# A change to a kernel

A Trainium2 kernel in raw Bass. Each change is traced through the code before it is run; then its result is given, and at the end why.

## The inputs

From the reference program:

~~~python
D_MODEL = 1024
BATCH = 1
SEQ = 256
DEPTH = 2
RET_HEAD_DIM = 128
RET_WIDTH = D_MODEL // 2
RET_HEADS = RET_WIDTH // RET_HEAD_DIM
HGRN_HEAD_DIM = 128
HGRN_WIDTH = D_MODEL - RET_WIDTH
HGRN_HEADS = HGRN_WIDTH // HGRN_HEAD_DIM
MIX_WIDTH = RET_WIDTH + HGRN_WIDTH
IN_WIDTHS = [RET_WIDTH] * 4 + [HGRN_WIDTH] * 5
IN_COLS = sum(IN_WIDTHS)
RET_CHUNK = 128
HGRN_CHUNK = 64
ROPE_BASE = 10000.0
N_EXPERTS = 16
CAPACITY_FACTOR = 2
EXPERT_FF = 1024
NORM_EPS = 1e-6
GRID_W = 64
CTX_LEN = 256
N_MIXERS = 2
N_POOL_GROUPS = 4
POOL_WINDOWS = (2, 4, 8, 16)
POOL_GROUP_DIM = D_MODEL // N_POOL_GROUPS
HEAD_DIM = 128
N_Q_HEADS = D_MODEL // HEAD_DIM
N_KV_HEADS = 2
Q_PER_KV = N_Q_HEADS // N_KV_HEADS
QKV_DIM = (N_Q_HEADS + 2 * N_KV_HEADS) * HEAD_DIM
ROPE_THETA = 10000.0
Q_BLOCK = 128
D_FF = 4 * D_MODEL
N_MOD = 6
EPS = 1e-6
N_POOL_LAYERS = (DEPTH + 1) // 2
N_ATTN_LAYERS = DEPTH // 2
_drawn_inputs = setup_inputs
def setup_inputs(seed=0):
    out = dict(first_inputs(seed))
    for name, value in second_inputs(seed + 1).items():
        if name != "x":
            out[name + "_2"] = value
    return out
def setup_inputs(seed=0):
    import zlib
    import numpy as np
    out = dict(_drawn_inputs(seed))
    spreads = {}
    factors = {'ret_norm_g': 3.622,
     'hgrn_norm_g': 3.33,
     'lower_bounds': 7.72,
     'norm2_g': 2.814,
     'final_norm_g': 2.946,
     'g_mix_pre_2': 3.313,
     'g_mlp_post_2': 2.847,
     'g_q_2': 8.0,
     'g_k_2': 8.0,
     'g_mix_post_2': 5.041,
     'pool_scale_2': 2.768}
    for name, (base, spread) in spreads.items():
        noise = np.random.default_rng([zlib.crc32(name.encode()), seed]).standard_normal(out[name].shape)
        drawn = base * np.exp(spread * noise) if base else spread * noise
        out[name] = __import__('jax').numpy.asarray(drawn.astype(out[name].dtype))
    for name, factor in factors.items():
        out[name] = (out[name] * factor).astype(out[name].dtype)
    return out
~~~

## The kernel

This version passes the check below. Parts that the changes do not touch are left out, as marked.

~~~python
import itertools
from contextlib import ExitStack
import numpy as np
import concourse.bass as bass
from concourse import mybir
ALU = mybir.AluOpType
ACT = mybir.ActivationFunctionType
F32 = mybir.dt.float32
F32R = mybir.dt.float32r
BF16 = mybir.dt.bfloat16
U8 = mybir.dt.uint8
U32 = mybir.dt.uint32
AX = mybir.AxisListType
P = 128
D = 1024
KC = D // P
S = 256
NT = S // P
DEPTH = 2
H4 = 4
# ... lines 21 to 35 left out
LEVELS = (1, 2, 4, 8, 16, 32, 64)
# ... lines 37 to 51 left out
RQ, RK, RV, RG, HQ, HFF, HFB, HI, HG = range(9)
ADA = "ada"
def mixer_items():
    return [RQ, RK, HFF, HFB, HQ, RV, ADA, HI, ADA, ADA, RG, ADA, ADA, HG, ADA]
ADA_EARLY, ADA_ALL = mixer_items().count(ADA), 12
ADA_LATE = range(ADA_EARLY, ADA_ALL)
GROUP = 4
# ... lines 59 to 65 left out
SPLIT = [n for n, kind in enumerate(mixer_items()) if kind != ADA]
# ... lines 67 to 70 left out
def build_program(nc, x, cols, w_in, w_out, w_router, w_gate, w_up, w_down, final_g, ctx_x, w_ada,
                  w_pool, pool_scale, w_qkv, g_qk, w_o, w_mlp_in, w_mlp_out, consts, masks,
# ... lines 73 to 76 left out
    def place(name, shape, dtype=F32, where=None):
        size = int(np.prod(shape[1:])) * (1 if dtype == U8 else 2 if dtype == BF16 else 4)
        offset = at[0] if where is None else here[where]
        here[name] = offset
        if where is None:
            at[0] += (size + 31) // 32 * 32
        return nc.alloc_sbuf_tensor_at(name, list(shape), dtype, offset=offset)
# ... lines 84 to 91 left out
    lb = place("lower_bound", [P, 3, DEPTH, H4])
    eps = place("eps", [P, 1])
    ssq = place("ssq", [P, 4])
# ... lines 95 to 101 stand in the diff
    xs = place("xs", [P, NT, D])
    xT = place("xT", [P, KC, S])
    r_at = at[0]
    rot = place("rot", [P, 2, NT, W4])
    RS_ = place("ret_scores", [P, NT, H4, S], where="rot")
    ret_v = place("ret_v", [P, NT, W4])
    ret_gate = place("ret_gate", [P, NT, W4])
# ... lines 109 to 120 stand in the diff
    ada_s = place("ada_rows", [P, 512])
    rstat = place("ret_stat", [P, 3, NT, H4])
    sq = place("square", [P, NT, W4], where="qdec")
    save = at[0]
    at[0] = r_at
    wr = place("router_sb", [P, KC, NEXP])
# ... lines 127 to 152 left out
    chid = place("ctx_hid", [P, 4, S], where="ctx_rows")
    ckk = place("ctx_k", [P, NT, NKV * P], where="ctx_band")
    at[0] = here["ctx_band"] + NT * NKV * P * 4
    cksq = place("ctx_k_square", [P, NT, NKV * P])
    cdg = place("ctx_diag", [P, KC, P], where="ctx_band")
    at[0] = here["ctx_band"] + KC * P * 4
    crow = place("ctx_gate_row", [P, D])
    gfin = place("final_g_row", [P, D], where="ctx_gate_row")
    cdiffT = place("ctx_diffT", [P, KC, S], where="xT")
    cxT = place("ctx_xT", [P, KC, S], where="xT")
# ... lines 163 to 218 left out
    def S_(name):
        if name not in sems:
            sems[name] = es.enter_context(nc.semaphore(name))
        return sems[name]
# ... lines 223 to 268 left out
    def wait_landed(pe, name):
        slot, _, value = items[name]
# ... lines 271 to 277 left out
    def take(pe, name, bank, readers=1):
        if frees[bank]:
            pe.wait_ge(bank_free[bank], frees[bank])
        frees[bank] += readers
        read_by[name] = (bank_free[bank], frees[bank])
        where_is[name] = (bank, None, None)
        return psum[bank]
    def fill(ins, name):
        bank = where_is[name][0]
        filled[bank] += 1
        where_is[name] = (bank, bank_full[bank], filled[bank])
        ins.then_inc(bank_full[bank], 1)
# ... lines 290 to 292 left out
    def full(eng, name):
        bank, sem, value = where_is[name]
        eng.wait_ge(sem, value)
        return psum[bank]
    def freed(eng, name):
        eng.wait_ge(*read_by[name])
    def free(ins, name):
        ins.then_inc(bank_free[where_is[name][0]], 1)
    def split_item(l, j):
        return items[("mix", l, SPLIT[j]) if j < len(SPLIT) else ("w_out", l, j - len(SPLIT))]
    def split_half(l, j, half):
        slot, part = split_item(l, j)[0], slice(half * SLOT // 2, (half + 1) * SLOT // 2)
        return (ring[:, slot, part], w_high[:, (SPLITS * l + j) % 2, part],
                w_low[:, slot, part])
    class InTurn:
        def __init__(self, eng, step_name):
            self.eng, self.step, self.mine, self.totals = eng, S_(step_name), None, {}
        def __call__(self, op):
            def run(*args, **kw):
                assert self.mine != "none", "the instruction before signals nothing"
# ... lines 313 to 317 left out
        def then_inc(self, sem, n, value=None):
            self.ins.then_inc(sem, n)
            self.totals[id(sem)] = self.totals.get(id(sem), 0) + n
            self.mine = (sem, value or self.totals[id(sem)])
        def tick(self, _=None):
            self.then_inc(self.step, 1)
        def free(self, _, name):
            self.then_inc(read_by[name][0], 1, read_by[name][1])
    def low_item(subtract, eng, l, j):
        by, halves = (("split_by_pool", POOL_HALVES) if eng is nc.gpsimd
                      else ("split_by_vector", VECTOR_HALVES))
        for half in range(2):
            if (j, half) not in halves:
                continue
# ... lines 332 to 334 left out
    def low_chunks(subtract, b):
        part = slice(2 * b, 2 * b + 2)
        high = xs_high[:, :, part, :].bitcast(F32).rearrange("p t c n -> p c t n")
# ... lines 338 to 344 stand in the diff
    block = es.enter_context(nc.Block())
    @block.tensor
    def _(pe):
        mm, turn = nc.tensor.matmul, nc.tensor.transpose
        turned = [None]
        def transposes(tag, src, ready, first=4):
            for t in range(NT):
                ready(t)
                for b in range(4):
                    bank = (first + b) % 8
                    ps = take(pe, (tag, b), bank) if t == 0 else psum[bank]
# ... lines 356 to 358 left out
                    if t == NT - 1:
                        fill(ins, (tag, b))
# ... lines 361 to 371 left out
        def product(ps, left, right, first, last):
            (lh, ll), (rh, rl) = left, right
            mm(ps, lh, rh, start=first, stop=False, skip_group_check=True)
            mm(ps, lh, rl, start=False, stop=False, skip_group_check=True)
            return mm(ps, ll, rh, start=False, stop=last, skip_group_check=True)
        def ada_item(layer, l_item, n, tag):
# ... lines 378 to 380 left out
            ps = take(pe, tag, 6)
            for k in range(2):
                for g in range(4):
                    ins = mm(ps[32 * g:32 * g + 32, :], cT[:, 2 * g + k, :], w[:, 2 * g + k, :],
                             start=k == 0, stop=k == 1)
            fill_and_release(ins, tag, l_item)
        def ada_columns(layer, n, tag):
            freed(pe, ("ada", layer, n))
            ps = take(pe, tag, 7)
            for j in range(4):
                ins = mm(ps[:, 2 * j:2 * j + 2], ada_s[:, j * P:(j + 1) * P], K("sel"),
                         start=True, stop=True)
            fill(ins, tag)
        pe.wait_ge(S_("consts"), 16)
        pe.wait_ge(S_("ones_ready"), 1)
        for l in range(DEPTH):
# ... lines 397 to 428 left out
            def project_rows(n, kind, t):
# ... lines 430 to 435 left out
                else:
                    fill(ins, name)
            def project_features(n, kind):
                it = ("mix", l, n)
                wh, wl = split_parts(SPLIT.index(n))
                for pair in range(2):
                    name = ("proj", l, kind, pair)
                    ps = take_proj(name)
                    for head in (2 * pair, 2 * pair + 1):
                        part = slice(head * P, (head + 1) * P)
                        for c in range(KC):
                            wait_split(SPLIT.index(n), c)
# ... lines 448 to 453 left out
                    else:
                        fill(ins, name)
            def turn_ret(i):
                pe.wait_ge(S_("rot_ready"), (2 * l + i) * NT + NT)
                for pair in range(2):
                    name = ("retT", l, i, pair)
                    ps = take(pe, name, 4 + 2 * i + pair)
# ... lines 461 to 465 left out
                    fill(ins, name)
            def ret_scores():
                for i in range(2):
                    for pair in range(2):
                        freed(pe, ("retT", l, i, pair))
                for head in range(H4):
                    name = ("ret_s", l, head)
                    ps = take(pe, name, 4 + head)
                    for t in range(NT):
                        ins = mm(ps[:, t * S:(t + 1) * S], retT[:, 1, head, t * P:(t + 1) * P],
                                 retT[:, 0, head, :], start=True, stop=True)
                    fill(ins, name)
            def hgrn_same():
# ... lines 479 to 481 left out
                for t in range(2):
                    name = ("same", l, t)
                    ps = take(pe, name, 4 + t)
                    for j in range(H4):
                        head, tile = (4 * t + j) // 2, j % 2
                        part = slice(tile * P, (tile + 1) * P)
# ... lines 488 to 510 stand in the diff
                for t in range(NT):
                    freed(pe, ("proj", l, RV, t))
                for t in range(NT):
                    name = ("ret_o", l, t)
                    ps = take_proj(name)
                    for head in range(H4):
                        part = slice(head * P, (head + 1) * P)
                        for j in range(NT):
                            ins = mm(ps[:, part], RS_[:, j, head, t * P:(t + 1) * P],
# ... lines 520 to 527 stand in the diff
                    name = ("hgrn_o", l, t)
                    ps = take_proj(name)
                    for head in range(H4):
                        part = slice(head * P, (head + 1) * P)
                        mm(ps[:, part], AD[:, 2 * head + t, :], hg_v[:, t, part],
                           start=True, stop=False)
# ... lines 534 to 545 stand in the diff
                        ada_columns(l, pending[0], ("ada_c", l, pending.pop()))
                    ada_item(l, ("mix", l, n), ada_n[0], ("ada", l, ada_n[0]))
                    pending.append(ada_n[0])
                    ada_n[0] += 1
                elif kind in (HQ, HFF, HFB):
                    project_features(n, kind)
                    if kind == HFF:
                        turn_ret(0)
                    elif kind == HFB:
                        turn_ret(1)
                    else:
                        ret_scores()
                        hgrn_same()
                else:
# ... lines 560 to 568 stand in the diff
            def late_ada(n):
                if n == ADA_LATE[0]:
                    ada_columns(l, n - 1, ("ada_c", l, n - 1))
                else:
                    late_columns(n - 1)
                ada_item(l, ("late", l, n), n, ("ada", l, n))
            def late_columns(n):
                name = ("ada_c", l, "late")
                freed(pe, ("ada", l, n))
                if n == ADA_LATE[0]:
                    late_bank[0] = take(pe, name, 7)
                for j in range(4):
                    at_ = 8 * (n - ADA_EARLY) + 2 * j
                    ins = mm(late_bank[0][:, at_:at_ + 2], ada_s[:, j * P:(j + 1) * P], K("sel"),
                             start=True, stop=True)
                if n == ADA_LATE[-1]:
                    fill(ins, name)
# ... lines 586 to 589 left out
            for t in range(NT):
                for n in range(2):
                    it = ("w_out", l, n)
                    name = ("w_out", l, n, t)
                    ins = rows_times(take(pe, name, 2 * n + t), t, len(SPLIT) + n,
# ... lines 595 to 597 left out
                    else:
                        fill(ins, name)
# ... lines 600 to 604 left out
            ps = take(pe, name, 4)
            pe.wait_ge(S_("router_landed"), 16 * (l + 1))
            for t in range(NT):
                for c in range(KC):
                    ins = mm(ps[:, t * NEXP:(t + 1) * NEXP], xT[:, c, t * P:(t + 1) * P],
                             wr[:, c, :], start=c == 0, stop=c == KC - 1)
            fill(ins, name)
# ... lines 612 to 614 left out
            ps = take(pe, name, 5)
            for t in range(NT):
                ins = turn(ps[0:NEXP, t * P:(t + 1) * P], aff[:, t, :], ident)
            fill(ins, name)
            for i in range(2):
                pe.wait_ge(S_("spread_ready"), 2 * l + i + 1)
                name = ("spread", l, i)
                ps = take(pe, name, (4, 0)[i])
                ins = mm(ps[:, :], ones[0:NEXP, :], spread[:, i, :, :].rearrange("e a b -> e (a b)"),
# ... lines 624 to 637 left out
            def turn_gates(g, half):
# ... lines 639 to 642 left out
                for k in range(2):
                    first = (GROUP - 2 * half - k) % GROUP
# ... lines 645 to 881 left out
        def mlp(l):
            T, tiles = S, NT
            first = [items[("mlp", l, n)][0] for n in range(4)]
# ... lines 885 to 989 left out
        ps = take(pe, "kT", 4)
# ... lines 991 to 1054 left out
    def _(act):
        turn = InTurn(act, "act_step")
        raw = nc.scalar.activation
        f, step, free = turn(raw), turn.tick, turn.free
        seen = {}
        def expect(name, k=1):
            seen[name] = seen.get(name, 0) + k
            act.wait_ge(S_(name), seen[name])
# ... lines 1063 to 1079 left out
        def high_chunks(tag, gain):
            for b in (1, 3):
                ps = full(act, (tag, b))
                for c in (2 * b, 2 * b + 1):
                    at_ = (c % 2) * S
                    step(f(xT[:, c, :], ps[:, at_:at_ + S], ACT.Identity, scale=gain(c)))
                    ins = f(xs_high[:, :, c, :],
                            ps[:, at_:at_ + S].rearrange("p (t n) -> p t n", t=NT),
                            ACT.Identity, scale=gain(c))
# ... lines 1089 to 1091 left out
        def high_item(l, j):
            slot, _, value = split_item(l, j)
            before = split_item(l, j - 2)[1] + 1 if j >= 2 else items[("mix", l, 0)][1]
            if before:
                act.wait_ge(weights_used, before)
            act.wait_ge(landed[slot], value)
            for half in range(2):
                whole, high, _ = split_half(l, j, half)
# ... lines 1100 to 1102 left out
        act.dma_start(AD[:, :, :].rearrange("p a b -> p (a b)")[:, 0:len(LEVELS) * P],
                      masks).then_inc(S_("masks"), 16)
        act.wait_ge(S_("ones_ready"), 1)
        act.wait_ge(S_("cols"), 16)
        def exp_and_silu():
            expect("lower_shifted")
            f(lb[:, 2, :, :], lb[:, 2, :, :], ACT.Exp).then_inc(S_("lower_exp"), 1)
            for i, name in enumerate(("c", "c_ctx")):
# ... lines 1111 to 1119 left out
        for l in range(DEPTH):
            for t in range(NT):
                norm_stats(1, lambda _, t=t: x_tile_ready(l)(t), lambda _, t=t: h[:, t, :],
                           lambda _, t=t: xs[:, t, :], first=t)
# ... lines 1124 to 1130 left out
            for d, kind in enumerate((HFF, HFB)):
                if (l, d) == (1, 0):
                    act.wait_ge(S_("ctx_saved"), 32)
                for pair in range(2):
                    name = ("proj", l, kind, pair)
# ... lines 1136 to 1148 stand in the diff
                    if head < H4 - 1:
                        step(ins)
                ins.then_inc(S_("forget_ready"), 1)
                for pair in range(2):
                    name = ("retT", l, d, pair)
                    ps = full(act, name)
                    free(f(retT[:, d, 2 * pair:2 * pair + 2, :],
                           ps[:, :].rearrange("p (a t) -> p a t", a=2), ACT.Copy), name)
            for pair in range(2):
                name = ("proj", l, HQ, pair)
                ps = full(act, name)
                free(f(hq[:, 2 * pair:2 * pair + 2, :],
# ... lines 1161 to 1163 left out
            for t in range(2):
                name = ("same", l, t)
                ps = full(act, name)
# ... lines 1167 to 1173 stand in the diff
                    ps = full(act, name)
                    free(f(ada_s[:, :], ps[:, :], ACT.Copy), name)
                    ada_n += 1
                elif kind in where:
                    for t in range(NT):
                        name = ("proj", l, kind, t)
# ... lines 1180 to 1193 stand in the diff
                    high_item(l, SPLITS - 2)
                if kind == HG:
                    for t in range(NT):
# ... lines 1197 to 1206 left out
                    expect("ret_sum_ready")
# ... lines 1208 to 1220 left out
            for t in range(NT):
                norm_stats(1, lambda _, t=t: out_ready(t), lambda _, t=t: h[:, t, :],
                           lambda _, t=t: xs[:, t, :], first=t)
            ada_row(ADA_LATE[0])
            odd_chunks(("x2", l), lambda c: xT[:, c, :], lambda c: C("norm2_g", KC * l + c))
            expect("router_max_ready")
# ... lines 1227 to 1327 left out
        def pre_norm(first, tiles=NT):
            norm_stats(tiles, next_rows, lambda t: x4[:, first + t, :],
                       lambda t: xs2[:, first + t, :], first=first)
        def post_norm(first, tiles=NT, ready=lambda t: expect("ys_ready")):
# ... lines 1332 to 1348 left out
        def mlp(l):
# ... lines 1350 to 1359 left out
            def blocks(i, last):
# ... lines 1361 to 1456 left out
    def _(dve):
        turn = InTurn(dve, "dve_step")
        tick, step, free = turn.tick, turn.tick, turn.free
        v = nc.vector
        tt, ts, stt = turn(v.tensor_tensor), turn(v.tensor_scalar), turn(v.scalar_tensor_tensor)
        copy, reciprocal, reduce = turn(v.tensor_copy), turn(v.reciprocal), turn(v.tensor_reduce)
        memset, top8, top8_at = turn(v.memset), turn(v.max), turn(v.max_index)
        replace, copy_where = turn(v.match_replace), turn(v.copy_predicated)
        seen = {}
        def expect(name, k=1):
            seen[name] = seen.get(name, 0) + k
            dve.wait_ge(S_(name), seen[name])
        def normalise(tiles, src, out, signal, first=0):
            expect("std_ready")
            step(reciprocal(rinv[:, first:first + tiles], std[:, first:first + tiles]))
            for t in range(tiles):
                ts(out(t), src(t), rinv[:, first + t:first + t + 1], None,
# ... lines 1474 to 1478 left out
        def even_chunks(tag, out, gain, shift=None):
            for b in (0, 2):
                ps = full(dve, (tag, b))
                for c in (2 * b, 2 * b + 1):
# ... lines 1483 to 1488 left out
                    if c % 2 == 0:
                        tick(ins)
                free(ins, (tag, b))
        def split_chunks(tag, gain):
            for b in (0, 1, 2, 3) if tag[0] == "mix" else (0, 2):
                if b % 2 == 0:
                    ps = full(dve, (tag, b))
                    for c in (2 * b, 2 * b + 1):
                        at_ = (c % 2) * S
                        tick(ts(xT[:, c, :], ps[:, at_:at_ + S], gain(c), None, ALU.mult))
# ... lines 1499 to 1501 left out
                        if c % 2 == 0:
                            tick(ins)
# ... lines 1504 to 1507 left out
        def lower_bounds():
# ... lines 1509 to 1511 left out
            tt(lb[:, 2, :, :], low, lb[:, 0, 0:1, :].broadcast_to([P, DEPTH, H4]),
               ALU.subtract).then_inc(S_("lower_shifted"), 1)
            expect("lower_exp")
            step(tt(lb[:, 0, 0, :], lb[:, 2, 0, :], lb[:, 2, 1, :], ALU.add))
            step(reciprocal(lb[:, 0, 1, :], lb[:, 0, 0, :]))
            step(tt(lb[:, 1, :, :], lb[:, 2, :, :], lb[:, 0, 1:2, :].broadcast_to([P, DEPTH, H4]),
                    ALU.mult))
            step(tt(lb[:, 0, 1, :], lb[:, 1, 0, :], lb[:, 1, 1, :], ALU.add))
            tick(tt(lb[:, 0, 0, :], lb[:, 1, 0, :], lb[:, 1, 0, :], ALU.subtract))
            step(tt(lb[:, 0, 1, :], lb[:, 0, 1, :], lb[:, 1, 0, :], ALU.subtract))
            step(ts(lb[:, 1, :, :], lb[:, 0, :, :], -1.0, 1.0, ALU.mult, ALU.add))
# ... lines 1523 to 1529 stand in the diff
        for l in range(DEPTH):
            for t in range(NT):
                normalise(1, lambda _: h[:, t, :], lambda _: xs[:, t, :], "xs_ready", first=t)
# ... lines 1533 to 1542 left out
            for i, kind in enumerate((RQ, RK)):
                for t in range(NT):
                    name = ("proj", l, kind, t)
# ... lines 1546 to 1548 left out
                    tick(tt(rope_t[:, 0, :].rearrange("p (h d) -> p h d", h=H4), rows_,
                            cos[:, t, :].unsqueeze(1).broadcast_to([P, H4, P]), ALU.mult))
                    for b in range(2):
                        ins = tt(rope_t[:, 1, :].rearrange("p (h b d) -> p h b d", h=H4, b=2)
                                 [:, :, b, :], halves[:, :, 1 - b, :],
                                 sin[:, t, b, :].unsqueeze(1).broadcast_to([P, H4, 64]), ALU.mult)
                        if b == 0:
                            tick(ins)
# ... lines 1557 to 1561 left out
            expect("forget_ready", 2)
            tt(hx[:, 0, :, :], hk[:, 0, :, :], hk[:, 1, :, :],
               ALU.add).then_inc(S_("k_sum_ready"), 1)
            decay = K("decay").rearrange("p (h c) -> p h c", h=H4)
            for head in range(H4):
                name = ("ret_s", l, head)
                ps = full(dve, name)
# ... lines 1569 to 1627 stand in the diff
                bias = C("b_ada", NMOD * KC * l + 4 * n, 4)
                free(tt(mods[:, l, 4 * n:4 * n + 4, :],
                        ps[:, 0:8].rearrange("p (a b) -> p a b", b=2),
                        bias.unsqueeze(2).broadcast_to([P, 4, 2]), ALU.add), name)
# ... lines 1632 to 1653 stand in the diff
                        ins = reduce(rstat[:, 0, t, :],
                                              sq[:, t, :].rearrange("p (h d) -> p h d", h=H4),
                                              AX.X, ALU.add)
                        if t == 0:
                            tick(ins)
                    ins.then_inc(S_("ret_sum_ready"), 1)
                    expect("std_ready")
                    step(reciprocal(rinv[:, 0:NT], std[:, 0:NT]))
                    for t in range(NT):
                        name = ("hgrn_o", l, t)
                        ps = full(dve, name)
                        freed(dve, ("proj", l, HG, t))
                        free(stt(xs[:, t, W4:D], ps[:, :], rinv[:, t:t + 1], hg_gate[:, t, :],
                                 ALU.mult, ALU.mult), name)
                    expect("ret_std_ready")
                    step(reciprocal(rstat[:, 2, :, :], rstat[:, 1, :, :]))
                    for t in range(NT):
                        freed(dve, ("proj", l, RG, t))
                        gate = ret_gate[:, t, :].rearrange("p (h d) -> p h d", h=H4)
                        step(tt(gate, gate, rstat[:, 2, t, :].unsqueeze(2)
                                .broadcast_to([P, H4, P]), ALU.mult))
# ... lines 1675 to 1680 left out
            for t in range(NT):
                for n in range(2):
                    name = ("w_out", l, n, t)
                    ps = full(dve, name)
                    part = slice(n * 512, (n + 1) * 512)
                    free(tt(h[:, t, part], h[:, t, part], ps[:, :], ALU.add), name)
                if t:
                    normalise(1, lambda _: by_chunk(h[:, t - 1, :]),
                              lambda _: chunks(xs[:, t - 1, :]), "xs_ready", first=t - 1)
            normalise(1, lambda _: by_chunk(h[:, NT - 1, :]), lambda _: chunks(xs[:, NT - 1, :]),
                      "xs_ready", first=NT - 1)
# ... lines 1692 to 1706 left out
            free(copy(affT[:, 0, :], ps[0:NEXP, 0:S]), name)
# ... lines 1708 to 1769 left out
            def ctx_normalise():
                normalise(NT, lambda t: cx[:, t, :], lambda t: cxn[:, t, :], "ctx_rows_ready",
                          first=2)
# ... lines 1773 to 1873 left out
        def normalise_x4(first, tiles=NT):
# ... lines 1875 to 1880 left out
        def add_branch(tag, i, row, first, tiles=NT):
# ... lines 1882 to 1916 left out
        def mlp(l, after):
# ... lines 1918 to 1948 left out
            def blocks(i, last):
# ... lines 1950 to 2029 left out
        for t in range(NT):
# ... lines 2031 to 2034 left out
            expect("k_std_ready")
# ... lines 2036 to 2038 left out
            step(tt(rows_, rows_, kst[:, 2, heads].unsqueeze(2).broadcast_to([P, NKV, P]),
# ... lines 2040 to 2042 left out
        ps = full(dve, "kT")
        free(copy(kT2[:, :, 0:S], ps[:, :].rearrange("p (g s) -> p g s", g=NKV)), "kT")
# ... lines 2045 to 2050 left out
        def take_values(head):
            name = ("o", head)
            ps = full(dve, name)
            free(copy(oT[:, head, :], ps[:, 0:S]), name)
# ... lines 2055 to 2079 left out
    def _(pool):
# ... lines 2081 to 2083 left out
        g.memset(zeros[:, :], 0.0).then_inc(S_("gate_T_full"), 1)
        g.memset(eps[:, :], EPS).then_inc(S_("scattered"), 1)
        g.memset(cT[:, :, :], 0.0).then_inc(S_("ones_ready"), 1)
        for l in range(DEPTH):
            low_item(turn(g.tensor_tensor), g, l, 0)
            for b in (1, 3):
# ... lines 2090 to 2097 stand in the diff
            g.dma_start(wr[:, :, :], w_router[l].rearrange("(p c) e -> p c e", c=KC)).then_inc(
                S_("router_landed"), 16)
            pool.wait_ge(weights_used, items[("moe", l, 0, 1)][1] + 1)
# ... lines 2101 to 2109 left out
            else:
# ... lines 2111 to 2114 left out
                freed(pool, ("ada_c", 0, "late"))
# ... lines 2116 to 2118 left out
            turn.tick()
            turn(g.tensor_tensor)(cdg[:, :, :], ident.unsqueeze(1).broadcast_to([P, KC, P]),
                                  cgate[:, :].unsqueeze(2).broadcast_to([P, KC, P]),
                                  ALU.mult).then_inc(S_("ctx_diag_ready"), 1)
            if l == 0:
# ... lines 2124 to 2126 left out
                for part, what in enumerate((cx, cy)):
# ... lines 2128 to 2140 left out
        tt = turn(g.tensor_tensor)
        def diagonal(l, which, s, post):
            at_ = (3 * which + 2) * KC
            tt(gate_col[:, :], mods[:, l, at_:at_ + KC, s], C(post, KC * l, KC), ALU.mult)
            turn.tick()
            tt(dg[:, :, :], ident.unsqueeze(1).broadcast_to([P, KC, P]),
               gate_col[:, :].unsqueeze(2).broadcast_to([P, KC, P]),
               ALU.mult).then_inc(S_("diag_ready"), 1)
        def split_odd_banks(tag):
            for b in (1, 3):
                freed(pool, (tag, b))
                part = slice(2 * b, 2 * b + 2)
# ... lines 2153 to 2165 left out
        slot, _, value = items[("mix2", 0, 0)]
# ... lines 2167 to 2186 left out
    def _(sp):
# ... lines 2188 to 2201 left out
        for l in range(DEPTH):
            ada_n = 0
# ... lines 2204 to 2212 left out
            def late(n):
# ... lines 2214 to 2230 left out
            for e in range(NEXP):
# ... lines 2232 to 2242 left out
                for n in LATE_AFTER.get(e, ()):
                    late(n)
        for l in range(DEPTH):
# ... lines 2246 to 2253 left out
            with sp.Fori(0, 4) as i:
                for n in range(4):
                    slot, number, _ = items[("mlp", l, n)]
                    sp.wait_ge(weights_used, 4 * i + (number - RING2 + 1))
                    if n < 2:
                        src = w_mlp_in[l, :, bass.ds(i * 1024 + n * 512, 512)]
# ... lines 2260 to 2262 left out
                    else:
                        src = w_mlp_out[l, bass.ds(i * 1024 + (n - 2) * 512, 512), :]
# ... lines 2265 to 2274 left out
def shape_constants():
    f = np.float32
    tok = np.arange(S)
    half = P // 2
    inv = f(10000.0) ** (-np.arange(half, dtype=f) / f(half))
    ang = tok.astype(f)[:, None] * inv[None, :]
    cos = np.concatenate([np.cos(ang)] * 2, 1)
    sin = np.concatenate([-np.sin(ang), np.sin(ang)], 1)
    def by_tile(a):
        return a.reshape(NT, P, -1).transpose(1, 0, 2).reshape(P, -1)
    gamma = np.log1p(-(2.0 ** (-5.0 - np.arange(H4, dtype=f)))).astype(f)
    dist = np.abs(np.arange(3 * P)[None, :] - P - np.arange(P)[:, None]).astype(f)
    decay = np.exp(gamma[None, :, None] * dist[:, None, :]) * HEAD_SCALE
    sel = np.zeros((P, 2), f)
    for g in range(4):
        for j in range(2):
            sel[32 * g + j, j] = 1
    token = np.stack([np.arange(P) + P * t for t in range(NT)], 1)
    delta = np.zeros((P, NEXP), f)
# ... lines 2294 to 2306 stand in the diff
        lo = np.clip(tok - w // 2, 0, S)
        hi = np.clip(tok + w - w // 2, 0, S)
        for t in range(S):
# ... lines 2310 to 2312 left out
    inv2 = f(10000.0) ** (-np.arange(0, half, 2, dtype=f) / f(half))
    ar = (tok // GRID_W).astype(f)[:, None] * inv2
    ac = (tok % GRID_W).astype(f)[:, None] * inv2
    cos2 = np.concatenate([np.cos(ar)] * 2 + [np.cos(ac)] * 2, 1)
    sin2 = np.concatenate([-np.sin(ar), np.sin(ar), -np.sin(ac), np.sin(ac)], 1)
    rope2 = np.concatenate([by_tile(cos2), by_tile(sin2)], 1)
    return consts, masks, np.ascontiguousarray(bands, f), np.ascontiguousarray(rope2, f)
def kernel(**inputs):
    import concourse.bacc as bacc
    from concourse.bass_utils import run_bass_kernel_spmd
    a = {k: np.asarray(v) for k, v in inputs.items()}
    def columns(v):
        return np.asarray(v).reshape(-1, P).T
    def row_columns(v):
        return np.asarray(v).reshape(-1, P, KC).transpose(1, 0, 2).reshape(P, -1)
    cols = np.concatenate([(row_columns if n == "norm2_g" else columns)(a[n]) for n in (
        "norm1_g", "norm2_g", "ret_norm_g", "hgrn_norm_g", "lower_bounds", "b_ada_2",
        "g_mix_pre_2", "g_mix_post_2", "g_mlp_pre_2", "g_mlp_post_2", "c_2", "c_ctx_2")], 1)
    assert cols.shape == (P, NCOLS)
    consts, masks, bands, rope2 = shape_constants()
    arrays = {
# ... lines 2334 to 2337 left out
        "w_qkv": a["w_qkv_2"][0], "g_qk": np.concatenate([a["g_q_2"][0], a["g_k_2"][0]]),
        "w_o": a["w_o_2"][0], "w_mlp_in": a["w_mlp_in_2"], "w_mlp_out": a["w_mlp_out_2"],
        "consts": consts, "masks": masks, "bands": bands, "rope2": rope2,
    }
    arrays = {f"in_{k}": np.ascontiguousarray(v) for k, v in arrays.items()}
    nc = bacc.Bacc("TRN2", target_bir_lowering=False, num_devices=1)
    args = {k[3:]: nc.dram_tensor(k, v.shape, mybir.dt.from_np(v.dtype),
                                  kind="ExternalInput").ap() for k, v in arrays.items()}
    out = nc.dram_tensor("out", (S, D), F32, kind="ExternalOutput").ap()
# ... lines 2347 to 2350 left out
~~~

## The check

Each version is built for the chip and then run in the instruction-level simulator with its race detector on. The run must end, and the outputs must be finite and agree with the reference within bounds. A version can fail by a data race, a semaphore race, a deadlock, NaN or inf, wrong values, a read of memory that it has not written, or a refusal by the build. The simulator fills memory that was never written with NaN and refuses most reads of bytes that still belong to an earlier tile.

## Change 1, to the kernel above

~~~diff
--- before.py
+++ after.py
@@ -95,7 +95,7 @@
     std = place("std", [P, 4])
     rinv = place("rinv", [P, 4])
     zeros = place("zeros", [P, P], BF16)
-    mask = place("mask_sb", [P, len(LEVELS), 2, P // 2], U8)
+    mask = place("mask_sb", [P, len(LEVELS), P], U8)
     h = place("h", [P, NT, D])
     h_at = here["h"]
     first_at = at[0]
@@ -109,12 +109,12 @@
     hg_v = place("hgrn_v", [P, NT, W4])
     hg_gate = place("hgrn_gate", [P, NT, W4])
     retT = place("retT", [P, 2, H4, S])
-    kdec = place("kdec", [P, 2, H4, S], where="retT")
+    kd = place("kdec", [P, H4, S], where="retT")
     hq = place("hgrn_q", [P, H4, S])
     hf = place("hgrn_f", [P, 2, H4, S])
     hk = place("hgrn_k", [P, 2, H4, S])
     hx = place("hgrn_x", [P, 2, H4, S])
-    qdec = place("qdec", [P, 2, H4, P])
+    qd = place("qdec", [P, H4, S])
     rope_t = place("rope_tmp", [P, 2, W4], where="qdec")
     AD = place("hgrn_diag", [P, 2 * H4, P])
     AO = place("hgrn_off", [P, 2, H4, P])
@@ -338,7 +338,16 @@
         return subtract(xT_low[:, part, :].rearrange("p c (t n) -> p c t n", t=NT),
                         xT[:, part, :].rearrange("p c (t n) -> p c t n", t=NT), high,
                         ALU.subtract)
-    units = [(m, d) for m in LEVELS for d in range(2)] + [(P, 0), (P, 1)]
+    FORWARD, BACKWARD = 1, 0
+    WIDTHS = LEVELS + (P,)
+    def view(x, m, first, step, wide=True):
+        ap = [[int(np.prod(x.shape[1:])), P], [step, 2], [2 * m, H4 * S // (2 * m)],
+              [1, m] if wide else [0, m]]
+        return bass.AP(x[:, :, :].tensor, first, ap)
+    def in_place(x, m):
+        return view(x, m, 0, m)
+    def by_half(x, m):
+        return view(x, m, 0, H4 * S + m)
     per_item = 16
     mlp_base = [items[("mlp", l, 0)][1] for l in range(DEPTH)]
     hid_done, out_done = [0, 4 * 8], [0, 4 * 8]
@@ -488,23 +497,19 @@
                         ins = mm(ps[:, j * P:(j + 1) * P], hx[:, 0, head, part], hq[:, head, part],
                                  start=True, stop=True)
                     fill(ins, name)
-            def hgrn_unit(u):
-                m, d = units[u]
-                name = ("unit", l, u)
-                pe.wait_ge(S_("level_ready"), len(units) * l + u + 1)
-                ps = take(pe, name, 4 + u % 2)
-                for head in range(H4):
-                    if m == P:
-                        ins = mm(ps[:, head * P:(head + 1) * P],
-                                 kdec[:, d, head, d * P:(d + 1) * P], qdec[:, d, head, :],
-                                 start=True, stop=True)
-                        continue
-                    for t in range(NT):
-                        j = 2 * head + t
-                        key = (hk if m == 1 else kdec)[:, d, head, t * P:(t + 1) * P]
-                        ins = mm(ps[:, j * 64:(j + 1) * 64], key,
-                                 qdec[:, d, head, t * 64:(t + 1) * 64], start=True, stop=True)
-                fill(ins, name)
+            def hgrn_level(lv):
+                pe.wait_ge(S_("level_ready"), len(WIDTHS) * l + lv + 1)
+                for i in range(2):
+                    name = ("level", l, lv, i)
+                    ps = take(pe, name, 4 + i)
+                    for j in range(H4):
+                        if WIDTHS[lv] < P:
+                            head, key, query = 2 * i + j // 2, j % 2, j % 2
+                        else:
+                            head, key, query = j, i, 1 - i
+                        ins = mm(ps[:, j * P:(j + 1) * P], kd[:, head, key * P:(key + 1) * P],
+                                 qd[:, head, query * P:(query + 1) * P], start=True, stop=True)
+                    fill(ins, name)
             def ret_out():
                 for head in range(H4):
                     freed(pe, ("ret_s", l, head))
@@ -520,8 +525,9 @@
                                      ret_v[:, j, part], start=j == 0, stop=j == NT - 1)
                     fill(ins, name)
             def hgrn_out():
-                for u in range(len(units) - 4, len(units)):
-                    freed(pe, ("unit", l, u))
+                for lv in range(len(WIDTHS) - 2, len(WIDTHS)):
+                    for i in range(2):
+                        freed(pe, ("level", l, lv, i))
                 for t in range(NT):
                     freed(pe, ("proj", l, HI, t))
                 for t in range(NT):
@@ -534,12 +540,11 @@
                         ins = mm(ps[:, part], AO[:, 1 - t, head, :], hg_v[:, 1 - t, part],
                                  start=False, stop=True)
                     fill(ins, name)
-            fill_u, ada_n, pending = [0], [0], []
-            def some_units(n):
-                for _ in range(n):
-                    if fill_u[0] < len(units):
-                        hgrn_unit(fill_u[0])
-                        fill_u[0] += 1
+            next_level, ada_n, pending = [0], [0], []
+            def one_level():
+                if next_level[0] < len(WIDTHS):
+                    hgrn_level(next_level[0])
+                    next_level[0] += 1
             for n, kind in enumerate(mixer_items()):
                 if kind == ADA:
                     if pending:
@@ -560,9 +565,8 @@
                     for t in range(NT):
                         project_rows(n, kind, t)
                         if n > 4:
-                            some_units(2)
+                            one_level()
                 if kind == HG:
-                    some_units(len(units))
                     ret_out()
                     hgrn_out()
             late_bank = [None]
@@ -1136,13 +1140,13 @@
                     ps = full(act, name)
                     part = slice(2 * pair, 2 * pair + 2)
                     z = ps[:, :].rearrange("p (a t) -> p a t", a=2)
-                    step(f(hf[:, d, part, :], z, ACT.Sigmoid))
+                    step(f(hf[:, 1 - d, part, :], z, ACT.Sigmoid))
                     free(f(hk[:, d, part, :], z, ACT.Sigmoid, scale=-1.0), name)
                 high_item(l, 4 + d)
                 if l == 0 and d == 0:
                     expect("lower_ready")
                 for head in range(H4):
-                    step(f(hf[:, d, head, :], hf[:, d, head, :], ACT.Identity,
+                    step(f(hf[:, 1 - d, head, :], hf[:, 1 - d, head, :], ACT.Identity,
                            scale=lb[:, 1, l, head:head + 1], bias=lb[:, 0, l, head:head + 1]))
                     ins = f(hk[:, d, head, :], hk[:, d, head, :], ACT.Identity,
                             scale=lb[:, 2, l, head:head + 1])
@@ -1167,7 +1171,7 @@
                 free(f(AD[:, 4 * t:4 * t + 4, :], ps[:, :].rearrange("p (a t) -> p a t", a=4),
                        ACT.Copy), name)
             where = {RV: ret_v, HI: hg_v, RG: ret_gate, HG: hg_gate}
-            u, ada_n = 0, 0
+            ada_n = 0
             for n, kind in enumerate(mixer_items()):
                 if kind == ADA:
                     name = ("ada", l, ada_n)
@@ -1180,14 +1184,13 @@
                         ps = full(act, name)
                         func = ACT.Silu if kind in (RG, HG) else ACT.Copy
                         free(f(where[kind][:, t, :], ps[:, :], func), name)
-                        for _ in range(2):
-                            if units[u][0] == P:
-                                name = ("unit", l, u)
+                        if (kind, t) == (HG, NT - 1):
+                            for i in range(2):
+                                name = ("level", l, len(LEVELS), i)
                                 ps = full(act, name)
-                                free(f(AO[:, units[u][1], :, :],
+                                free(f(AO[:, i, :, :],
                                        ps[:, :].rearrange("p (a t) -> p a t", a=H4),
                                        ACT.Copy), name)
-                            u += 1
                 if n > 5 and n + 3 in SPLIT:
                     high_item(l, SPLIT.index(n + 3))
                 if n == SPLIT[-1] - 1:
@@ -1523,7 +1526,7 @@
             ts(lb[:, 2, :, :], lb[:, 1, :, :], HEAD_SCALE, None,
                ALU.mult).then_inc(S_("lower_ready"), 1)
             dve.wait_ge(S_("masks"), 16)
-            copy(mask[:, :, :, :].rearrange("p a b c -> p (a b c)"),
+            copy(mask[:, :, :].rearrange("p a b -> p (a b)"),
                  AD[:, :, :].rearrange("p a b -> p (a b)")[:, 0:len(LEVELS) * P]).then_inc(
                 S_("masks_ready"), 1)
         dve.wait_ge(S_("x_landed"), 16)
@@ -1569,59 +1572,39 @@
                 tick(tt(RS_[:, 0, head, :], ps[:, 0:S], decay[:, head, P:3 * P], ALU.mult))
                 free(tt(RS_[:, 1, head, :], ps[:, S:2 * S], decay[:, head, 0:2 * P], ALU.mult),
                      name)
-            def split(x, m):
-                return x.rearrange("p h (n b m) -> p (h n) b m", b=2, m=m)
-            def prepare(u):
-                m, d = units[u]
-                q_half, k_half = (1, 0) if d == 0 else (0, 1)
-                if m > 1:
-                    if u == 2:
-                        expect("kdec_ready")
-                    if m == P:
-                        part = slice(k_half * P, (k_half + 1) * P)
-                        tick(tt(kdec[:, d, :, part], hk[:, d, :, part], hx[:, d, :, part],
-                                ALU.mult))
-                    else:
-                        tick(tt(split(kdec[:, d, :, :], m)[:, :, k_half, :],
-                                split(hk[:, d, :, :], m)[:, :, k_half, :],
-                                split(hx[:, d, :, :], m)[:, :, k_half, :], ALU.mult))
-                if m == P:
-                    part = slice(q_half * P, (q_half + 1) * P)
-                    ins = tt(qdec[:, d, :, :], hq[:, :, part], hf[:, d, :, part], ALU.mult)
+            def prepare(lv):
+                m = WIDTHS[lv]
+                if m == 1:
+                    tick(copy(in_place(kd, m), by_half(hk, m)))
                 else:
-                    ins = tt(qdec[:, d, :, :].rearrange("p h (n m) -> p (h n) m", m=m),
-                             split(hq[:, :, :], m)[:, :, q_half, :],
-                             split(hf[:, d, :, :], m)[:, :, q_half, :], ALU.mult)
-                ins.then_inc(S_("level_ready"), 1)
-            def widen(u):
-                m, d = units[u]
-                q_half, k_half = (1, 0) if d == 0 else (0, 1)
-                prod, excl = split(hf[:, d, :, :], m), split(hx[:, d, :, :], m)
+                    tick(tt(in_place(kd, m), by_half(hk, m), by_half(hx, m), ALU.mult))
+                tt(in_place(qd, m), in_place(hq, m), by_half(hf, m),
+                   ALU.mult).then_inc(S_("level_ready"), 1)
+            def widen(lv):
+                m = WIDTHS[lv]
+                after, before = hx[:, 0, :, :], hx[:, 1, :, :]
+                split = lambda x: x.rearrange("p h (n b m) -> p (h n) b m", b=2, m=m)
                 shape = [P, H4 * S // (2 * m), m]
-                end = m - 1 if d == 0 else 0
-                whole_q = prod[:, :, q_half, end:end + 1]
-                whole_k = prod[:, :, k_half, end:end + 1]
+                late, early = (split(hf[:, FORWARD, :, :])[:, :, 1, m - 1:m],
+                               split(hf[:, BACKWARD, :, :])[:, :, 0, 0:1])
                 if m == 1:
-                    tick(memset(excl[:, :, q_half, :], 1.0))
-                    tick(copy(excl[:, :, k_half, :], whole_q))
+                    tick(memset(view(hx, m, m, H4 * S - m), 1.0))
+                    tick(copy(split(after)[:, :, 0, :], late))
+                    tick(copy(split(before)[:, :, 1, :], early))
                 else:
-                    tick(tt(excl[:, :, k_half, :], excl[:, :, k_half, :],
-                            whole_q.broadcast_to(shape), ALU.mult))
-                tick(tt(prod[:, :, q_half, :], prod[:, :, q_half, :],
-                                  whole_k.broadcast_to(shape), ALU.mult))
-            def merge(u):
-                m, d = units[u]
-                name = ("unit", l, u)
-                ps = full(dve, name)
-                q_half = 1 if d == 0 else 0
-                blocks = P // (2 * m)
-                outs = AD[:, :, :].rearrange("p a (n b m) -> p a n b m", b=2, m=m)
-                wide = [P, 2 * H4, blocks, m]
-                where = mask[:, LEVELS.index(m), d, :].rearrange("p (n m) -> p n m", m=m)
-                free(copy_where(outs[:, :, :, q_half, :],
-                                       where.unsqueeze(1).broadcast_to(wide),
-                                       ps[:, :].rearrange("p (a n m) -> p a n m", a=2 * H4, m=m)),
-                     name)
+                    tick(tt(split(after)[:, :, 0, :], split(after)[:, :, 0, :],
+                            late.broadcast_to(shape), ALU.mult))
+                    tick(tt(split(before)[:, :, 1, :], split(before)[:, :, 1, :],
+                            early.broadcast_to(shape), ALU.mult))
+                tick(tt(by_half(hf, m), by_half(hf, m), view(hf, m, m, H4 * S - 1, False),
+                        ALU.mult))
+            def merge(lv):
+                for i in range(2):
+                    name = ("level", l, lv, i)
+                    ps = full(dve, name)
+                    free(copy_where(AD[:, 4 * i:4 * i + 4, :],
+                                    mask[:, lv, :].unsqueeze(1).broadcast_to([P, 4, P]),
+                                    ps[:, :].rearrange("p (a t) -> p a t", a=4)), name)
             def ada_bias(n):
                 name = ("ada_c", l, n)
                 ps = full(dve, name)
@@ -1632,22 +1615,22 @@
             for pair in range(2):
                 freed(dve, ("proj", l, HQ, pair))
                 freed(dve, ("same", l, pair))
-            u, ada_n = 0, 0
-            def one_unit(u):
-                prepare(u)
-                if units[u][0] < P:
-                    widen(u)
-                if 1 <= u <= 2 * len(LEVELS):
-                    merge(u - 1)
+            lv, ada_n = 0, 0
+            def one_level(lv):
+                prepare(lv)
+                if lv:
+                    merge(lv - 1)
+                if WIDTHS[lv] < P:
+                    widen(lv)
             for kind in mixer_items()[5:]:
                 if kind == ADA:
                     if ada_n:
                         ada_bias(ada_n - 1)
                     ada_n += 1
                 else:
-                    for _ in range(4):
-                        one_unit(u)
-                        u += 1
+                    for _ in range(2):
+                        one_level(lv)
+                        lv += 1
                 if kind == HG:
                     for t in range(NT):
                         expect("ret_sq_ready")
@@ -2090,8 +2073,6 @@
                 freed(pool, (("x1", l), b))
                 low_chunks(turn(g.tensor_tensor), b).then_inc(S_("mix_x_split_by_pool"), 1)
             low_item(turn(g.tensor_tensor), g, l, BY_VECTOR)
-            freed(pool, ("ret_s", l, H4 - 1))
-            g.memset(kdec[:, :, :, :], 0.0).then_inc(S_("kdec_ready"), 1)
             for j in range(BY_VECTOR + 1, SPLITS):
                 low_item(turn(g.tensor_tensor), g, l, j)
             freed(pool, ("w_out", l, 0, 0))
@@ -2294,13 +2275,10 @@
     delta[:NEXP] = np.eye(NEXP)
     consts = np.concatenate([np.eye(P), by_tile(cos), by_tile(sin), decay.reshape(P, -1), sel,
                              token, delta], 1).astype(f)
-    masks = np.zeros((P, len(LEVELS), 2, P // 2), f)
     s = np.arange(P)[:, None]
-    u = np.arange(P // 2)[None, :]
-    for i, m in enumerate(LEVELS):
-        same = s // (2 * m) == u // m
-        masks[:, i, 0] = same & (s % (2 * m) < m)
-        masks[:, i, 1] = same & (s % (2 * m) >= m)
+    u = np.arange(P)[None, :]
+    masks = np.stack([(s // (2 * m) == u // (2 * m)) & (s // m != u // m) for m in LEVELS],
+                     1).astype(f)
     masks = masks.reshape(P, -1)
     bands = np.zeros((len(WINDOWS), S, S), f)
     for g, w in enumerate(WINDOWS):
~~~

### Trace

1. The hunks in order:
 - `mask`: `[P, 7, 2, 64]` becomes `[P, 7, P]` U8, still 896 bytes.
 - `kdec [P,2,H4,S]` becomes `kd [P,H4,S]` over `retT`. `qdec [P,2,H4,P]` becomes `qd [P,H4,S]`.
 - `units` (16 entries) becomes `WIDTHS` (8 entries), with hand-built patterns `view`, `in_place`, `by_half`.
 - PE: `hgrn_unit` becomes `hgrn_level`, which fills banks 4 and 5 per level. `hgrn_out` frees and the call counts follow.
 - ACT: `hf` is stored at index `1 - d`. `AO` is evacuated only at (HG, t=1).
 - DVE: the mask copy has a new shape; `prepare`, `widen`, `merge` and `one_level` are rewritten, with two levels per projection.
 - Pool: the memset of `kdec` and `kdec_ready` are removed.
 - Host: masks become full 128-wide.

2. Patterns. For `hk`, `hx`, `hf` a row is 2*4*256 = 2048 elements; for `kd`, `qd`, `hq` it is 1024. Dim 0 steps exactly one row, as the Trainium skill's SBUF page requires. `by_half` at m=1 starts at 0 and 1025 and steps by 2: index 0 even tokens, index 1 odd tokens. At m=128 the starts are 0 and 1152, step 256, count 4, run 128; the last element is 1152+768+127 = 2047, inside the row. `in_place` at m=128 ends at 128+768+127 = 1023, inside 1024. Three free dims everywhere. Bounds close.

3. Do the halves carry the right direction? `hk[0]` is forward and its early half is the key; `hk[1]` late is backward. `hf[:, 1 - d]` puts backward at 0 and forward at 1, so `by_half(hf)` gives backward early and forward late, which are the queries. This agrees with the former `q_half, k_half`. Closed by `FORWARD, BACKWARD = 1, 0`.

4. `widen`. The memset view starts at m=1 with step 1023: offsets 1 and 1024, so `hx[0]` odd and `hx[1]` even become 1.0, the former `q_half` of each. The final multiply reads `view(hf, m, m, H4*S - 1, False)`: offset m in backward (first of the late half) and m+1023 = 1024+m-1 in forward (last of the early half). Neither is in the written set, backward early and forward late, so the in-place multiply does not feed on its own result. The values are right.

5. PE indexing. For m<128, j gives head 2i+j//2 and tile j%2, so AD slot 4i+j = 2*head+tile. For m=128, i=0 pairs key tile 0 with query tile 1 and i=1 the opposite; `AO[:, i]` matches the use `AO[:, 1 - t]` with `hg_v[:, 1 - t]`. The mask `(s // (2m) == u // (2m)) & (s // m != u // m)` selects exactly the cross-half pairs. Each output is 4*128 = 512 fp32, one bank. Closed.

6. Counts. PE runs `one_level()` for RV, HI, RG, HG at two values of t each: 8 levels. DVE runs 4*2 = 8, and `level_ready` reaches 8 per layer against `len(WIDTHS) * l + lv + 1`. `merge` takes levels 0 to 6 (called for lv=1..7), and ACT frees level 7, one reader each. The counts meet. PE's take of bank 4 for level lv needs `merge(lv-1)`, which follows `prepare(lv)` on DVE with no dependence on level lv; no cycle appears there.

7. Removed Pool memset. `kdec_ready` is gone from both sides. Is zeroing still needed? `in_place(kd, m)` writes both halves, all 1024 elements, each level, so no byte is unwritten. Could `kd` overwrite `retT` while `ret_scores` reads it? DVE passes `full(dve, ("ret_s", l, head))` for all four heads before `prepare(0)`, and each fill comes on completion of the matmuls. Closed by `ps = full(dve, name)` in that loop.

8. `qd` shares bytes with `rope_t` and `sq`, 4096 bytes each. `rope_t` is read and written by DVE before the scores. Its four kilobytes equal 4*256*4 for `qd`. ACT's passage into the square stage follows its own `full` of level 7; the writer lines for `sq` are left out, so nothing more is claimed of them.

9. Reuse of `kd` and `qd` between levels. The old code wrote `kdec[:, d]` and `qdec[:, d]`, with d alternating: unit u reused the buffers of unit u-2, and `merge(u-2)` had run within `one_unit(u-1)`, whose `full(dve, name)` waited for unit u-2's matmuls. Now there is one buffer for all levels. Does any wait stand between PE's reads of level lv and DVE's writes for level lv+1?
 - Trip lv=0: `prepare(0)` copies into `kd`, multiplies into `qd`, raises `level_ready` to 1. `if lv:` is false, so no merge. `widen(0)` works on `hx` and `hf` only.
 - Trip lv=1, straight after, in the same `for _ in range(2)` of RV: the first line is `prepare(1)`, that is `tick(tt(in_place(kd, m), by_half(hk, m), by_half(hx, m), ALU.mult))`, then `tt(in_place(qd, m), ...)`. `merge(0)`, with `full(dve, ("level", 0, 0, i))`, comes only after it.
 - PE for level 0: `pe.wait_ge(S_("level_ready"), 1)`, then eight matmuls reading `kd[:, head, ...]` and `qd[:, head, ...]`.

10. Could another wait order them? The InTurn wrapper's state `self.mine` is set by its own `then_inc` or `free`, meaning DVE's own last increment; its inner lines are left out, but the printed members hold only DVE's semaphore and value. In `widen(0)` every operation is a `tick`, a `dve_step` increment that PE does not signal. There is no ADA item between levels 0 and 1, so no `ada_bias` wait intervenes. Nothing printed makes DVE wait for PE level 0. The Bass rule also requires a semaphore across engines.

11. Is it merely theoretical? PE reaches level 0 after RV's t=0 row projection, while DVE may run `prepare(0)`, `widen(0)` and `prepare(1)` without it. The matmuls can read bytes of level 1, or half-written ones. `level_ready >= 1` is satisfied by 2 as well, so PE is not protected. The same hole stands at lv=1 to 2, within reach of whatever ADA waits fall between, and at 2 to 3 within HI. At 6 to 7, in HG, `merge(6)` again follows `prepare(7)`.

12. Remaining places. `hx[:, 0]` is read by `hgrn_same` and rewritten by `widen(0)`; closed by `freed(dve, ("same", l, pair))`. `mask` read shape `[P, 4, P]` equals the output and data shapes of `copy_where`. Next layer's ACT write of `retT` follows ACT's `full` of level 7, ordered after PE's last read of `kd`.

13. Weighing. The arithmetic, bounds, counts and masks hold. The fault is the write-after-read on `kd` and `qd` between DVE's `prepare(lv+1)` and PE's level lv matmuls, certain to be unordered from level 0 of layer 0. Wrong values could follow too, but the race detector should meet the unordered accesses first. The forecast is a data race in SBUF.

Verdict before the run: it fails with a data race (chance of passing: 3 in 100).

### Result

The version failed with a data race.

~~~text
RaceCondition: Single-core race (core 0)
WRITE(kdec_73) without proper synchronization with prior op READ(kdec_73) which is PE instruction #457, but this WRITE is only synchronized with PE instructions through #432.
Prior Instruction I-682 :  PE Matmult wait:S[bank_free4]>=4 out=[dt.float32@bank4_set:[[512, 128], [1, 128]]] in=[dt.float32@qdec_78_set:[[1024, 128], [1, 128]], dt.float32@kdec_73_set:[[1024, 128], [1, 128]]] start_tensor_calc=True stop_tensor_calc=True tile_size=(128, 128) tile_position=(0, 0) 
Current Instruction I-9070 : DVE TensorTensor wait:S[dve_step]>=33 out=[dt.float32@kdec_73_set:[[1024, 128], [2, 2], [4, 256], [1, 2]]] in=[dt.float32@hgrn_k_76_set:[[2048, 128], [1026, 2], [4, 256], [1, 2]], dt.float32@hgrn_x_77_set:[[2048, 128], [1026, 2], [4, 256], [1, 2]]] op=AluOpType.mult  update:S[dve_step]++1
~~~

## Trying a fix

Step 9 found it. The message's write, I-9070 with runs `[1, 2]`, is the `kd` product of `prepare(1)`; its wait, `dve_step` at 33, is DVE's own. The read is PE instruction #457, I-682, a level 0 matmul, beyond the #432 that DVE has seen.

~~~diff
--- before.py
+++ after.py
@@ -1618,7 +1618,7 @@
             lv, ada_n = 0, 0
             def one_level(lv):
-                prepare(lv)
                 if lv:
                     merge(lv - 1)
+                prepare(lv)
                 if WIDTHS[lv] < P:
                     widen(lv)
~~~

`merge(lv - 1)` waits for both fills of the previous level, so all its reads of `kd` and `qd` finish before `prepare(lv)` writes, at every level. PE needs only `prepare(lv - 1)` for those fills, already issued, so no cycle shows; `bank_free` and `level_ready` keep their counts. `widen` still follows both, after `prepare` has read `hf` and `hx`. What remains is a second fault that the race hid, in patterns or left-out lines. Chance of passing: 90 in 100.

The patched version passed the check.

The pass confirms the order fault and that the swap keeps the counts; it was not run on a chip. The swap cures the race at every level and keeps the single buffers. It gives up letting `prepare(lv)` run beside the matmuls of level lv-1. The forecast's "PE needs only `prepare(lv - 1)`" is false: `take(pe, name, 4 + i)` also waits for earlier bank frees, and row projections come first.

## Why change 1 failed

Engines need a semaphore between dependent accesses: the Trainium skill's architecture page calls unsynchronised concurrent access to the same memory a real hazard. Before the change, alternation by d left two trips between writes to one buffer, so a merge placed after `prepare` was early enough. With a single buffer the wait that `merge` holds must come before the write. A chip could multiply level 0 queries with level 1 keys (not run).

The trace in hindsight. Step 9 decided it, and its account of what protected the first kernel holds. Step 10 excluded other waits, resting partly on the left-out `InTurn` lines; the message settles that doubt. Step 11 left the passage from level 1 to 2 open behind possible ADA waits. The printed code settles it: the one ADA item between RV and HI meets `if ada_n:` at 0, so it waits for nothing and the hole is there too. Step 11 also passes over 4 to 5, within RG, which has the same hole. The swap closes these together, though no run tested them one by one. Step 8 left the writer of `sq` unseen; the patched version's run passed with it in place.

To carry over. When a change folds alternating operand buffers into one, find the wait by which the writer learns that the other engine has read the last contents, and check that it comes before the next write and not just later in the same trip.
